# A change to a kernel

A Trainium2 kernel in raw Bass. Each change is traced through the code before it is run; then its result is given, and at the end why.

## The inputs

From the reference program:

~~~python
D_MODEL = 2048
BATCH = 1
SEQ = 256
DEPTH = 2
NORM_EPS = 1e-6
BLOCK = 128
LRU_WIDTH = 1024
LRU_BLOCKS = 8
LRU_BLOCK_DIM = LRU_WIDTH // LRU_BLOCKS
CONV_WIDTH = 4
LRU_C = 8.0
SWA_Q_HEADS = 16
SWA_KV_HEADS = 2
SWA_HEAD_DIM = 64
SWA_GROUP = SWA_Q_HEADS // SWA_KV_HEADS
SWA_WIDTH = SWA_Q_HEADS * SWA_HEAD_DIM
SWA_KV_WIDTH = SWA_KV_HEADS * SWA_HEAD_DIM
WINDOW = 128
EVEN_SPLITS = [LRU_WIDTH, LRU_WIDTH, SWA_WIDTH, SWA_KV_WIDTH, SWA_KV_WIDTH, SWA_WIDTH]
EVEN_IN = sum(EVEN_SPLITS)
EVEN_MIX = LRU_WIDTH + SWA_WIDTH
MLA_HEADS = 8
MLA_Q_RANK = 768
MLA_KV_RANK = 512
MLA_NOPE = 128
MLA_ROPE = 64
MLA_V = 128
MLA_WIDTH = MLA_HEADS * MLA_V
ROPE_THETA = 10000.0
DIFF_HEADS = 8
DIFF_QK = 64
DIFF_V = 2 * DIFF_QK
DIFF_QK_WIDTH = DIFF_HEADS * 2 * DIFF_QK
DIFF_WIDTH = DIFF_HEADS * DIFF_V
DIFF_LAYER_IDX = 1
DIFF_LAMBDA_INIT = 0.8 - 0.6 * math.exp(-0.3 * DIFF_LAYER_IDX)
ODD_IN = sum(ODD_SPLITS)
ODD_MIX = MLA_WIDTH + DIFF_WIDTH
GRID_W = 64
CTX_LEN = 256
def setup_inputs(seed=0):
    out = dict(first_inputs(seed))
    for name, value in second_inputs(seed + 1).items():
        if name != "x":
            out[name + "_2"] = value
    return out
def setup_inputs(seed=0):
    import zlib
    import numpy as np
    out = dict(_drawn_inputs(seed))
    spreads = {}
    factors = {'l0_gate_x_b': 8.0,
     'l0_gate_a_b': 8.0,
     'l0_sinks': 6.919,
     'l1_q_norm': 8.0,
     'l1_kv_norm': 8.0,
     'l1_lambda_q2': 4.414,
     'l1_lambda_k2': 3.03,
     'l1_subln': 4.736,
     'norm_w_2': 4.799,
     'final_norm_w_2': 2.816}
    for name, (base, spread) in spreads.items():
        noise = np.random.default_rng([zlib.crc32(name.encode()), seed]).standard_normal(out[name].shape)
        drawn = base * np.exp(spread * noise) if base else spread * noise
        out[name] = __import__('jax').numpy.asarray(drawn.astype(out[name].dtype))
    for name, factor in factors.items():
        out[name] = (out[name] * factor).astype(out[name].dtype)
    return out
~~~

## The kernel

This version passes the check below. Parts that the changes do not touch are left out, as marked.

~~~python
from contextlib import ExitStack
import numpy as np
import concourse.bass as bass
from concourse import mybir
F32 = mybir.dt.float32
F32R = mybir.dt.float32r
ALU = mybir.AluOpType
ACT = mybir.ActivationFunctionType
AX = mybir.AxisListType.X
ds = bass.ds
P = 128
T = 256
TT = T // P
H = T // 2 + 1
D = 2048
KT = D // P
EPS = 1e-6
N_PARAM, N_MISC = (1, 6, 8), 7
RING = 4
SLOT = 1152
LRU_W = 1024
SWA_Q, SWA_KV, SWA_D = 1024, 128, 64
C_K = 2 * LRU_W + SWA_Q
C_V = C_K + SWA_KV
C_G = C_V + SWA_KV
# ... lines 26 to 40 left out
COUNT = {s: n for s, n, _ in STAGES}
PIECES = {s: p for s, _, p in STAGES}
BANKS = {"diff": (0, 1, 2, 3), "mla": (2, 3, 0, 4, 1), "ret": (0, 2, 1, 3, 4), "conv": (0, 1, 2, 3)}
BANKS = {s: BANKS.get(s, (0, 1)) for s, _, _ in STAGES}
PAIRS = {"lru": ((0, 1), (2, 3)), "swa": ((2, 3), (0, 1)), "cq": ((2, 3), (0, 1)), "four": ((2, 3), (0, 1)),
# ... lines 46 to 49 left out
for _s, _n, _p in STAGES:
# ... lines 51 to 53 left out
ADA_RING, ADA_N, ADA_K = 4, 512, D // P
_units = [("lru", 2, (4, 5, 5)), ("lru", 3, (4, 5, 5))] + [("swa", i, (1, 5, 6)) for i in range(4)]
_units += [("out0", i, range(8)) for i in (1, 2, 3)]
# ... lines 57 to 71 stand in the diff
LOOPS = {s: [(i, i + 1) for i in range(COUNT[s])] for s in ("lru", "swa", "out0", "cq", "diff", "mla", "out1", "four",
                                                                "out2", "out3")}
# ... lines 74 to 76 left out
ADA_B, G_Q, G_KV, G_SUB, C_X = (1, 0), (1, 96), (1, 102), (1, 106), (1, 107)
CONV3_W, C_CTX, G_FIN = (2, 0), (2, 96), (2, 112)
# ... lines 79 to 84 left out
    before = np.where(j > i, 0.0, NEG).astype(f)
# ... lines 86 to 99 left out
    cos64, sin64 = tables((pos[None, :] * freq[:, None]).astype(f))
    rot = rotation(32)
    rot[64:, 64:] = rot[:64, :64]
    first = np.concatenate([ident, band, full, np.concatenate([cos64, cos64], 0),
                            np.concatenate([sin64, sin64], 0), rot], 1)
    inv = (f(10000.0) ** (-np.arange(32, dtype=f) / f(32))).astype(f)
    row = (np.arange(T) // 64).astype(f)
# ... lines 107 to 125 left out
    return np.ascontiguousarray(first, dtype=f), np.ascontiguousarray(second, dtype=f)
def build(nc, d, out, stop_after=None):
    ctx = ExitStack()
    with ctx:
        phase = [ctx]
        def sb(name, shape, dt=F32):
            return phase[0].enter_context(nc.sbuf_tensor(name, shape, dt))
        sems = {}
        def sem(name):
            sems[name] = ctx.enter_context(nc.semaphore(name))
            return sems[name]
        w_raw = sb("w_raw", [P, RING, SLOT])
        w_hi = sb("w_hi", [P, RING, SLOT], F32R)
        w_lo = sb("w_lo", [P, RING, SLOT], F32R)
        x = sb("x_res", [P, TT, D])
        act = sb("act_hl", [P, KT, 2 * T], F32R)
        y = sb("y_mix", [P, 32 * T])
        yt = y[:, :].rearrange("p (k n) -> p k n", n=T)
        pc = sb("param_cols", [P, 3, P])
        ident = sb("ident", [P, P])
# ... lines 146 to 152 stand in the diff
        sinks = sb("sinks", [P, 16])
        nlam = sb("neg_lambda", [P, 2])
# ... lines 155 to 160 left out
        dif_stat = sb("diff_stat", [P, 3, 2 * TT])
        pa = ExitStack()
# ... lines 163 to 175 stand in the diff
        act2 = sb("act2_hl", [P, KT, 2 * T], F32R)
        const_b = sb("const_b", [P, 3588])
# ... lines 178 to 180 left out
        acc_x2 = sb("acc_x2", [P, ADA_N])
# ... lines 182 to 185 left out
        cos64 = const_a[:, 768:1024]
        sin64 = const_a[:, 1024:1280]
        rot64 = const_a[:, 1280:1408]
# ... lines 189 to 201 left out
        zt = y[:, 16 * T:16 * T + TT * CQ_COLS].rearrange("p (t n) -> p t n", t=TT)
# ... lines 203 to 208 stand in the diff
        weighted = y[:, 4 * T:8 * T].rearrange("p (t n) -> p t n", t=TT)
        PS = ctx.enter_context(nc.psum_tensor("banks", [P, 8, 512], F32))
        def bank(n):
            return PS[:, n, :]
        def half_of(b, n):
            return PS[:, b, n * T:(n + 1) * T]
# ... lines 215 to 223 left out
        s_w = [sem(f"weights_landed{k}") for k in range(RING)]
# ... lines 225 to 227 left out
        s_full = sem("proj_banks_full")
# ... lines 229 to 235 stand in the diff
        s_cb = sem("const_b_landed")
# ... lines 237 to 249 left out
        s_stw = sem("state_weights")
        s_n = {k: sem(f"norm_{k}") for k in ("sum", "mean", "root", "diag", "rows", "rows_sb", "psum", "tile", "hi", "lo")}
# ... lines 252 to 260 left out
        s_gbias = sem("gate_bias_landed")
        S = {}
        for stage, names in {
            "lru": ("conv", "gates", "gate", "tanh", "sig", "y"),
            "swa": ("keys", "gate", "scores", "max", "exp", "prob", "probT", "probT_sb", "o", "y"),
            "cq": ("squares", "mean", "root", "scaled", "turned", "hi", "lo", "rope_raw", "rot"),
            "diff": ("keys", "gate", "scores", "max", "exp", "prob", "probT", "probT_sb", "o", "sq", "mean", "root", "tok", "tokT", "y"),
            "mla": ("gate", "rot", "rope", "scores", "max", "exp", "prob", "probT", "probT_sb", "o", "y"),
# ... lines 269 to 276 left out
        last = order if stop_after is None else order[:order.index(stop_after) + 1]
# ... lines 278 to 303 left out
        NORM_BANKS = {0: 0, 1: 8, 3: 16, 4: 24, 5: 32}
# ... lines 305 to 308 left out
        def ada_steps(stage, first, i, p):
# ... lines 310 to 316 stand in the diff
                return [(ADA_K * (ADA_FOUR + n) + q, q) for q in steps.get(p, ())]
            if stage == "conv" and 1 <= first < 5:
                return [(ADA_K * (i - 1 + ADA_CONV) + q, q) for q in SIXTEENTHS.get(p, ())]
            return []
# ... lines 321 to 338 stand in the diff
        GROUPS["out2"] = GROUPS["out3"] = [(2 * q, 2) for q in range(8)] + [(KT + f, n) for f, n in FOURS]
        MIX0 = {"out0": 0, "out1": 4, "out2": 9, "out3": 21}
# ... lines 341 to 347 left out
        def _(sp):
            def x_chunk(c):
                part = slice(512 * c, 512 * c + 512)
                sp.dma_start(x[:, :, part], d["x"][0].rearrange("(t p) n -> p t n", p=P)[:, :, part]).then_inc(s_x[c], 16)
# ... lines 352 to 430 left out
            def load_ada(stage, i, a, k):
# ... lines 432 to 445 stand in the diff
                        g = PIECE0[stage] + PIECES[stage] * i + p
                        pieces = sources(stage, i, p)
                        if not isinstance(g, int) or g >= RING:
                            sp.wait_ge(s_lo, g - (RING - 1))
                        for dst, src in pieces:
                            sp.dma_start(dst(w_raw[:, p % RING, :]), src).then_inc(s_w[p % RING], 16)
                        if stage == "lru" and first == 0 and p < 3:
                            x_chunk(p + 1)
                        if stage == "lru" and first == 0 and 3 <= p < 6:
                            parameter_rows(p - 3)
                        for a, k in ada_steps(stage, first, i, p):
                            if stage == "ret" and first == 0 and k == 0:
                                sp.wait_ge(s_n["psum"], NORM_BANKS[3] + 8)
                            if stage == "four" and first == 1 and k == 0:
                                sp.wait_ge(S["ret"]["o"], COUNT["ret"])
# ... lines 461 to 464 left out
            if stop_after is None:
                for n, (first, end) in enumerate(STORES):
                    sp.wait_ge(s_first, n + 1)
                    sp.dma_start(out[0, 0:P, first:end], x[:, 0, first:end]).then_inc(s_out, 16)
# ... lines 469 to 471 left out
                sp.wait_ge(s_out, 16 * (len(STORES) + len(QUARTERS)))
# ... lines 473 to 482 left out
        lru_xc, lru_g, lru_gi, lru_gr, lru_r, lru_u, lru_sg = (
            scr_a[:, 518 + 512 * n:1030 + 512 * n] for n in range(7))
        gate_w = scr_a[:, 4102:4614].rearrange("p (b w n) -> p b w n", b=2, w=2)
# ... lines 486 to 491 stand in the diff
        dif_sq, dif_tok = view(scr_a[:, 2560:3072], 4, P), view(scr_a[:, 3072:3584], TT, T)
# ... lines 493 to 495 left out
        ret_qk, ret_tmp, _, _, ret_kc, ret_vc, ret_S, ret_D, ret_xi = (
# ... lines 497 to 505 left out
        gate_rows = scr_b[:, 2560:4608]
# ... lines 507 to 515 left out
        def pcol(which, n, width=1):
            tile, first = which
            return pc[:, tile, ds(first + n, width)]
# ... lines 519 to 559 left out
        def _(pool):
            nc.gpsimd.memset(y[:, 0:3 * P], 0.0)
            nc.gpsimd.memset(ones[:, :], 1.0).then_inc(s_set, 1)
            pool.wait_ge(s_used, 2)
            pool.dma_start(sinks[:, :], d["l0_sinks"].partition_broadcast(P)).then_inc(s_misc, 16)
            pool.dma_start(lg[:, :], d["ret_decay_logit_2"].rearrange("o a h -> (o a h)").partition_broadcast(P))\
                .then_inc(s_misc, 16)
            for n, name in enumerate(("l1_lambda_q1", "l1_lambda_k1", "l1_lambda_q2", "l1_lambda_k2")):
                pool.dma_start(lam_rows[:, n, :], d[name].partition_broadcast(P)).then_inc(s_misc, 16)
            gx = d["l0_gate_x_w"].rearrange("b k n -> k b n")
            ga = d["l0_gate_a_w"].rearrange("b k n -> k b n")
            def gates(i):
                pool.dma_start(gate_w[:, :, 0, :], gx[:, ds(2 * i, 2), :]).then_inc(s_gw, 16)
# ... lines 573 to 578 stand in the diff
            if wanted("ret"):
                pool.wait_ge(S["cq"]["lo"], 4)
                for n in range(CTX_PARTS):
                    pool.wait_ge(s_used, pieces_before("diff", 1) + 4 * n)
                    t, part = n // 4, slice(512 * (n % 4), 512 * (n % 4) + 512)
                    pool.dma_start(ctx_sb[:, t, part], d["ctx_2"][0, t * P:(t + 1) * P, part]).then_inc(s_ctx, 16)
                pool.wait_ge(s_yl, MIX0["out1"] + len(GROUPS["out1"]))
# ... lines 586 to 591 stand in the diff
                pool.wait_ge(s_cb, 16)
# ... lines 593 to 595 left out
                pool.dma_start(gate_rows, d["ada_b_2"][0, 2 * D:3 * D].partition_broadcast(P)).then_inc(s_gbias, 16)
# ... lines 597 to 602 left out
            if wanted("conv"):
                pool.wait_ge(s_n["lo"], NORM_BANKS[5] + 8)
                pool.dma_start(gate_rows, d["ada_b_2"][1, 2 * D:3 * D].partition_broadcast(P)).then_inc(s_gbias, 16)
            if wanted("out3"):
                pool.wait_ge(s_yl, MIX0["out3"] + len(GROUPS["out3"]))
                pool.dma_start(gain_bc, d["final_norm_w_2"].partition_broadcast(P)).then_inc(s_gain, 16)
        @block.scalar
        def _(sc):
            def split(stage):
                def run(i, hook, first=0):
                    for p in range(PIECES[stage]):
                        g = pieces_before(stage, i) + p
                        landed(sc, stage, i, p)
                        if not isinstance(g, int) or g >= RING:
                            sc.wait_ge(s_used, g - (RING - 1))
                        for dst, src in layouts(stage, i, p):
                            last = nc.scalar.activation(dst(w_hi[:, p % RING, :]), src(w_raw[:, p % RING, :]), ACT.Copy)
                        last.then_inc(s_hi, 1)
                        hook(p)
                return run
            def copy(dst, src, **k):
                return nc.scalar.activation(dst, src, ACT.Copy, **k)
# ... lines 625 to 630 left out
            def turned_high(k, n):
                pair, b = TURN_ORDER[k][n], turned_bank(k, n)
                gains = G_L0 if k == 0 else G_L1
                sc.wait_ge(s_n["psum"], NORM_BANKS[k] + n + 1)
# ... lines 635 to 754 left out
            def cq(p, i):
# ... lines 756 to 759 left out
                for t in range(TT):
                    full(sc, "cq", i, 1 + t)
                    z, r = pair_bank("cq", i, t), stat[:, 3, t:t + 1]
                    for first, end, row in CQ_PARTS[i]:
                        nc.scalar.activation(y[:, 512 * t + first:512 * t + end], z[:, first:end], ACT.Square, scale=r,
                                             accum_out=cq_stat[:, row, t:t + 1])
# ... lines 766 to 771 left out
            def cq_end(p, i=2):
# ... lines 773 to 779 left out
                def highs(tiles):
                    for kt in tiles:
                        last = copy(cn[:, kt, 0:T], latent_half(kt), scale=latent_gain(kt))
                    last.then_inc(s["hi"], 1)
# ... lines 784 to 786 left out
                if p == 8:
# ... lines 788 to 794 stand in the diff
                if p == 2:
                    sc.wait_ge(s["y"], i + 1)
                    full(sc, "diff", i, 1)
                    copy(at_q, bank(A), scale=64 ** -0.5).then_inc(s_free, 1)
                    full(sc, "diff", i, 2)
                    copy(at_k, bank(B)).then_inc(s_free, 1)
                    full(sc, "diff", i, 3)
                    copy(at_v[:, 0:T], half_of(C, 0), scale=stat[:, 3, 0:1])
                    nc.scalar.activation(at_g[:, 0:T], half_of(C, 1), ACT.Silu, scale=stat[:, 3, 0:1]).then_inc(s_free, 1)
# ... lines 804 to 806 left out
                    copy(at_v[:, T:2 * T], half_of(3, 0), scale=stat[:, 3, 1:2]).then_inc(s_free, 1)
# ... lines 808 to 929 left out
            def decay_ready():
# ... lines 931 to 938 stand in the diff
                        **{p: [lambda p=p: norm_hi(k, dst, (p + 1,), bias)] for p in (3, 4, 5, 6)}}
            def after_out(k, sums, bias):
                return norm_steps([root_table, sums, lambda: norm_root(k)], k, act, bias)
            def shift(cols, first):
                return lambda f: cols[:, first + f:first + f + 1]
# ... lines 944 to 948 left out
            def context_scale(t):
                if t == 0:
                    sc.wait_ge(s_croot, 1)
                return copy(ctx_sb[:, t, :], ctx_sb[:, t, :], scale=stat[:, 3, t:t + 1])
            def context_tile(b):
# ... lines 954 to 961 stand in the diff
                                                scale=modc[:, 0, f:f + 1], bias=ada_c[:, f:f + 1])
                last.then_inc(s_n["tile"], 1)
                nc.scalar.drain()
                copy(act2[:, 2 * b:2 * b + 2, 0:T], tmp).then_inc(s_n["hi"], 1)
            def weighted_squares(i, t):
                return nc.scalar.activation(weighted[:, t, :], weighted[:, t, :], ACT.Square,
                                            accum_out=parts[:, TT + t, ds(i, 1)])
# ... lines 969 to 973 left out
            def second_block():
# ... lines 975 to 977 left out
                for t in range(TT):
                    sc.wait_ge(s_free, bank_count("out1", n, t + 1))
                    nc.scalar.activation(junk[:, 512 * t:512 * t + 512], x[:, t, ds(out_cols(n), 512)], ACT.Square,
                                         accum_out=parts[:, t, n:n + 1])
# ... lines 982 to 988 left out
            def step(post, n, i):
                return lambda: post(n, i)
# ... lines 991 to 1044 left out
            if wanted("out1"):
                n = COUNT["mla"] - 1
                post1, _ = out_sums("out1")
                def out1_and_context(p, i):
# ... lines 1049 to 1061 left out
                    at = {(1, 6): 0, (1, 7): 1, (2, 0): 2, (2, 1): 3, (2, 2): 4, (2, 3): 5, (2, 4): 6, (2, 6): 7}
                    if (i, p) in at:
                        context_tile(at[i, p])
                stage_loop(sc, "out1", split("out1"), out1_and_context, placed({
# ... lines 1066 to 1068 left out
                    3: [step(mla, 4, n)],
                    5: [step(mla, 6, n)],
# ... lines 1071 to 1077 stand in the diff
                    if p == 5:
                        sc.wait_ge(S["ret"]["y"], COUNT["ret"] + 1)
# ... lines 1080 to 1100 left out
            if wanted("out3"):
# ... lines 1102 to 1111 left out
                for t in range(TT):
                    sc.wait_ge(s_added, COUNT["out2"] + n + t + 2)
                    nc.scalar.activation(junk[:, 512 * t:512 * t + 512], x[:, t, ds(out_cols(n), 512)], ACT.Square,
                                         accum_out=parts[:, t, n:n + 1]).then_inc(s_n["sum"], 1)
# ... lines 1116 to 1118 left out
                    if t == 0:
                        for first, end in STORES:
                            copy(x[:, 0, first:end], gained[:, 0, first:end], scale=stat[:, 3, 0:1]).then_inc(s_first, 1)
                        nc.scalar.drain()
                for q, (first, end) in enumerate(QUARTERS[2:]):
                    copy(x[:, 1, first:end], gained[:, 1, first:end], scale=stat[:, 3, 1:2]).then_inc(s_third, 1)
# ... lines 1125 to 1128 left out
        def _(ve):
            drain = nc.vector.drain
# ... lines 1131 to 1164 stand in the diff
                        g = pieces_before(stage, i) + p
                        ve.wait_ge(s_hi, g + 1)
                        for dst, src in layouts(stage, i, p):
                            last = tt(dst(w_lo[:, p % RING, :]), src(w_raw[:, p % RING, :]),
                                      dst(w_hi[:, p % RING, :]).bitcast(F32), ALU.subtract)
# ... lines 1170 to 1179 stand in the diff
                total, mean, near, r = (stat[:, row, 0:n] for row in range(4))
                ve.wait_ge(s_n["sum"], SUMS[k] + 1)
# ... lines 1182 to 1184 left out
                if k == 4:
# ... lines 1186 to 1189 left out
                    stt(mean[:, TT:], mean[:, 0:TT], EPS, mean[:, TT:], ALU.mult, ALU.add).then_inc(s_n["mean"], 1)
                else:
                    ts(mean, total, 1.0 / D, EPS, ALU.mult, ALU.add).then_inc(s_n["mean"], 1)
# ... lines 1193 to 1265 left out
            def norm_steps(first, *args):
                return {2: [first], 3: [lambda: normed(*args, (4,))], 4: [lambda: normed(*args, (5,))],
                        5: [lambda: normed(*args, (6,))], 6: [lambda: normed(*args, (7,)), drain]}
# ... lines 1269 to 1394 left out
            def cq_end(p, i=2):
# ... lines 1396 to 1415 left out
                def lows(group, tiles):
                    ve.wait_ge(s["hi"], group)
# ... lines 1418 to 1420 left out
                    last.then_inc(s["lo"], 1)
# ... lines 1422 to 1427 left out
                if p == 13:
# ... lines 1429 to 1435 stand in the diff
                s = S["diff"]
                if p == 2:
                    drain()
                    ve.wait_ge(s_free, bank_count("diff", i, 2))
# ... lines 1440 to 1593 left out
                ve.sem_inc(S["conv"][name], 1)
            def none(p, i):
                pass
            def step(post, n, i):
                return lambda: post(n, i)
# ... lines 1599 to 1695 left out
                add_by_tile("out2")
# ... lines 1697 to 1793 left out
                split("conv")(0, placed(norm_steps(last_block, *norm5)))
# ... lines 1795 to 1797 left out
            if wanted("out3"):
# ... lines 1799 to 1830 left out
                for first, end in QUARTERS[:2]:
                    ts(x[:, 1, first:end], gained[:, 1, first:end], stat[:, 3, 1:2], None, ALU.mult).then_inc(s_second, 1)
        @block.tensor
        def _(te):
            mm = nc.tensor.matmul
            HIGHS, LOWS, ALL = (True, False), (False, True), (True, True)
            def features(out, slot, c, a, kt, start, stop, which=ALL):
                hi, lo = w_hi[:, slot, c:c + P], w_lo[:, slot, c:c + P]
                r = None
                if which[0]:
                    mm(out, hi, a[:, kt, 0:T], start=start, stop=False, skip_group_check=True)
                    r = mm(out, hi, a[:, kt, T:2 * T], start=False, stop=False, skip_group_check=True)
                if which[1]:
                    r = mm(out, lo, a[:, kt, 0:T], start=False, stop=stop, skip_group_check=True)
                return r
            def tokens(out, slot, c, n, a, kt, t, start, stop, which=ALL):
                return tokens_of(out, w_hi[:, slot, c:c + n], w_lo[:, slot, c:c + n], a, kt, t, start, stop, which)
            def tokens_of(out, hi, lo, a, kt, t, start, stop, which=ALL):
                ah, al = a[:, kt, t * P:(t + 1) * P], a[:, kt, T + t * P:T + (t + 1) * P]
                r = None
                if which[0]:
                    mm(out, ah, hi, start=start, stop=False, skip_group_check=True)
                    r = mm(out, al, hi, start=False, stop=False, skip_group_check=True)
                if which[1]:
                    r = mm(out, ah, lo, start=False, stop=stop, skip_group_check=True)
                return r
# ... lines 1857 to 1877 left out
            def half(b, n):
                return PS[:, b, n * T:(n + 1) * T]
# ... lines 1880 to 1888 left out
            def products(stage, i, p, which, tiles):
# ... lines 1890 to 1952 left out
                if stage == "mla":
# ... lines 1954 to 1961 left out
                    if p < 6:
                        if p == 4 and which[0]:
                            enter(stage, i, 2)
                        for t in range(2):
                            kt = CQ_T + 2 * (p - 4) + t
                            st, sp_ = p == 4 and t == 0, p == 5 and t == 1
                            for h in range(2):
                                r = features(half(C, h), slot, t * 512 + h * 256, cn, kt, st and h == 0, sp_, which)
                            hi, lo = (w[:, slot, t * 512:(t + 1) * 512].rearrange("p (h n) -> p h n", h=2)[:, :, P:2 * P]
                                      for w in (w_hi, w_lo))
                            for k in range(TT):
                                r = tokens_of(half(3, k), hi, lo, cn, kt, k, st and k == 0, sp_, which)
                        return r
# ... lines 1975 to 1983 left out
                if stage == "ret":
# ... lines 1985 to 1999 left out
                    for k in range(TT):
                        if fresh:
                            enter(stage, i, 4 + k)
                        r = tokens(PS[:, 3 + k, 0:384], slot, 128, 384, act2, p, k, first, last, which)
                        if last and k == 0:
                            filled(r)
                    return r
                blocks = [w[:, slot, 0:1024].rearrange("p (a b n) -> p b a n", a=2, b=2) for w in (w_hi, w_lo)]
                for b in range(4):
                    if fresh:
                        enter(stage, i, 1 + b)
                    hi, lo = (w[:, 1 - b // 2, :, :] for w in blocks)
                    r = tokens_of(bank(b), hi, lo, act, p, b % 2, first, last, which)
# ... lines 2013 to 2031 stand in the diff
                    by_tile = (stage, first) in TILES_APART
                    whole = PIECES[stage] - (RING if by_tile else 0)
# ... lines 2034 to 2041 stand in the diff
                        for k in range(TT):
# ... lines 2043 to 2165 left out
            def cq_end(p, i=2):
# ... lines 2167 to 2176 left out
                if p == 9:
                    te.wait_ge(s["lo"], 2)
# ... lines 2179 to 2185 stand in the diff
                if p == 2:
                    te.wait_ge(s_free, all_left("diff", i))
# ... lines 2188 to 2196 left out
                if p == 10:
                    te.wait_ge(s["probT_sb"], i + 1)
                    v, t2 = halves(at_v), view(dif_t, 2, 384)
                    for h in range(2):
                        at = slice(h * P, (h + 1) * P)
# ... lines 2202 to 2212 left out
            def mla(p, i):
# ... lines 2214 to 2221 left out
                if p == 1:
# ... lines 2223 to 2229 left out
                    for h, (rq, rk) in enumerate(ropes):
                        for lo, hi, q0, keys in parts:
                            r = mm(PS[:, 5 + h, lo:hi], rq[:, q0:q0 + P], rk[:, 0:keys], start=False, stop=True,
                                   skip_group_check=True)
# ... lines 2234 to 2244 left out
            def ret(p, i):
                s = S["ret"]
                if p == 1:
# ... lines 2248 to 2250 left out
                    for n in range(2):
                        for t in range(TT):
                            r = mm(half(6, n), kc[:, 2 * n + t, :], vc[:, t, :], start=t == 0, stop=t == TT - 1,
                                   skip_group_check=True)
# ... lines 2255 to 2261 stand in the diff
                    r.then_inc(s["scores"], 1)
                if p == 7:
# ... lines 2264 to 2267 left out
                    for t in range(TT):
                        at = slice(t * P, (t + 1) * P)
# ... lines 2270 to 2345 left out
            def step(post, n, i):
                return lambda: post(n, i)
# ... lines 2348 to 2375 left out
            if wanted("out1"):
                n = COUNT["mla"] - 1
                def context_pairs(p, i):
                    if i == 1 and p >= 4:
                        context_pair(p - 4)
# ... lines 2381 to 2392 stand in the diff
            if wanted("four"):
# ... lines 2394 to 2398 left out
            if wanted("conv"):
                def first_columns():
                    te.wait_ge(s_added, COUNT["out2"] - 1)
                    te.wait_ge(s_acol, ADA_CONV)
                norm(5, x, first_columns, lambda: te.wait_ge(s_added, COUNT["out2"] + 1))
# ... lines 2404 to 2412 left out
def kernel(**inputs):
    import concourse.bacc as bacc
    from concourse.bass_utils import run_bass_kernel_spmd
# ... lines 2416 to 2421 stand in the diff
    out = nc.dram_tensor("out_0", (1, T, D), F32, kind="ExternalOutput").ap()
# ... lines 2423 to 2425 left out
~~~

## The check

Each version is built for the chip and then run in the instruction-level simulator with its race detector on. The run must end, and the outputs must be finite and agree with the reference within bounds. A version can fail by a data race, a semaphore race, a deadlock, NaN or inf, wrong values, a read of memory that it has not written, or a refusal by the build. The simulator fills memory that was never written with NaN and refuses most reads of bytes that still belong to an earlier tile.

## Change 1, to the kernel above

~~~diff
--- before.py
+++ after.py
@@ -57,15 +57,12 @@
 _units += [("cq", i, range(8)) for i in (1, 2)] + [("diff", i, (0, 1, 2, 3, 4, 9, 10, 11, 12, 13)) for i in range(4)]
 _units += [("mla", i, (4, 5, 5, 6, 6, 7)) for i in (1, 2, 3)]
 _units += [("out1", 0, (1, 4, 5, 7)), ("out1", 1, range(8))]
-ADA_AT, ADA_SUM = {}, {}
+ADA_AT = {}
 _where = [(s, i, p) for s, i, ps in _units for p in ps]
 for _n, _at in enumerate(_where):
     ADA_AT[_at] = ADA_AT.get(_at, ()) + (_n,)
-_first = [(s, i) for s in ("lru", "kv", "swa", "out0", "cq", "diff", "mla", "out1") for i in range(COUNT[s])]
-for _n in range(8):
-    _s, _i, _p = _where[ADA_K * (_n + 1) - 1]
-    ADA_SUM[_first[_first.index((_s, _i)) + 1]] = _n
 SIXTEENTHS = {2: (0,), 3: (1, 2), 4: (3,), 5: (4, 5), **{p: (p,) for p in range(6, 16)}}
+LATE_STEPS = {p: (2 * p - 16, 2 * p - 15) for p in range(8, 16)}
 FIRST_STEPS = {p: (p - 2,) for p in range(2, 8)}
 OTHER_STEPS = {**{p: (p + 6,) for p in range(6)}, 6: (12, 13), 7: (14, 15)}
 ADA_RET, ADA_FOUR, ADA_CONV, ADA_END = 8, 16, 20, 24
@@ -146,7 +143,10 @@
         ones = sb("ones", [P, P])
         ada_x = sb("ada_x", [P, 96])
         ada_c = sb("ada_c", [P, 32])
-        silu_c = sb("silu_c", [P, 2, KT])
+        silu_c = sb("silu_c", [P, KT])
+        ada_parts = sb("ada_parts", [P, 2, 4, 4])
+        ada_sums = sb("ada_sums", [P, 2, 4])
+        ada_products = sb("ada_products", [P, 1])
         modc = sb("mod_cols", [P, 3, KT])
         lg = sb("log_gamma", [P, 2 * RET_H])
         state_w = sb("state_w", [P, RET_H, 4])
@@ -163,13 +163,11 @@
         phase[0] = pa
         const_a = sb("const_a", [P, 1408])
         ada_ring = sb("ada_ring", [P, ADA_RING, ADA_N])
-        acc_x = sb("acc_x", [P, 2, ADA_N])
-        acc_c = sb("acc_c", [P, 2, ADA_N])
+        cond_rows = sb("cond_rows", [P, 2, D])
         root_row = sb("root_row", [P, T])
         cn = sb("c_norm", [P, CQ_T + CKV_T, 2 * T], F32R)
-        k_raw = sb("k_rope_raw", [P, T])
         k_rot = sb("k_rope", [P, T])
-        scr_a = sb("scr_a", [P, 4864])
+        scr_a = sb("scr_a", [P, 4616])
         pa.close()
         pb = ExitStack()
         phase[0] = pb
@@ -203,6 +201,7 @@
         ctx_sb = y[:, 16 * T:32 * T].rearrange("p (t n) -> p t n", t=TT)
         ada_ring2 = y[:, 16 * T:24 * T].rearrange("p (r n) -> p r n", r=ADA_RING)
         ada_ring3 = const_b[:, 1536:3584].rearrange("p (r n) -> p r n", r=ADA_RING)
+        cond_row2 = y[:, 24 * T:32 * T]
         gain_bc = y[:, 8 * T:16 * T]
         junk = y[:, 0:8 * T]
         gained = ctx_sb
@@ -229,7 +228,8 @@
         s_free = sem("proj_banks_free")
         s_aw = [sem(f"ada_landed{k}") for k in range(ADA_RING)]
         s_au = sem("ada_piece_used")
-        s_aps = sem("ada_cols_in_psum")
+        s_aps = sem("ada_rows_in_psum")
+        s_cond = sem("condition_rows_landed")
         s_acol = sem("ada_cols_read")
         s_gw = sem("gate_w_landed")
         s_fno = sem("fno_landed")
@@ -310,7 +310,7 @@
             if (stage, first, p) in ADA_AT:
                 return [(a, a % ADA_K) for a in ADA_AT[stage, first, p]]
             if stage == "ret":
-                return [(ADA_K * (i + ADA_RET) + q, q) for q in SIXTEENTHS.get(p, ())]
+                return [(ADA_K * (i + ADA_RET) + q, q) for q in (SIXTEENTHS if first else LATE_STEPS).get(p, ())]
             if stage == "four" and first >= 1 or stage == "out2" and first == 0 and p < 8:
                 n = (i - 1) // 2 if stage == "four" else 3
                 steps = FIRST_STEPS if stage == "four" and i % 2 else OTHER_STEPS
@@ -321,18 +321,11 @@
         def ada_ring_of(stage):
             return {"ret": ada_ring2, "four": ada_ring3, "out2": ada_ring3, "conv": ada_ring3}.get(stage, ada_ring)
         def ada_group(stage, first, i):
-            if (stage, first) in ADA_SUM:
-                n = ADA_SUM[stage, first]
-                at = (7, 10, 13) if stage == "diff" else (6, 3, 6) if stage == "cq" else (7, 5, 7)
-                return n, 4 * n, at[0], acc_x[:, n % 2, :], acc_c[:, n % 2, :], at[1], at[2], None
-            if stage == "ret" and first > 0 or stage == "four" and first == 0:
-                n = i - 1 if stage == "ret" else COUNT["ret"] - 1
-                return n + ADA_RET, 4 * n + 48, 7, acc_x2, None, 0, 2, None
             if stage == "four" and first in (3, 5, 7) or stage == "out2" and first == 1:
                 n = (i - 3) // 2 if stage == "four" else 3
-                return n + ADA_FOUR, None, 7, acc_x2, None, 1, 2, 3 - n
+                return n + ADA_FOUR, 1, 2, 3 - n
             if stage == "conv" and 2 <= first < 6:
-                return i - 2 + ADA_CONV, None, 7, acc_x2, None, 0, 2, i - 2
+                return i - 2 + ADA_CONV, 0, 2, i - 2
             return None
         FOURS = [(4 * q, 4) for q in range(4)]
         GROUPS = {"out0": FOURS, "out1": [FOURS[0], FOURS[2], FOURS[3], (4, 2), (6, 2)]}
@@ -432,14 +425,14 @@
                 if not isinstance(a, int) or a >= ADA_RING:
                     sp.wait_ge(s_au, a - (ADA_RING - 1))
                 layer = 1 if stage in ("ret", "conv") else 0
-                if stage in ("four", "out2"):
-                    first = 3 * D - ADA_N * (a // ADA_K - ADA_FOUR + 1)
+                if stage in ("four", "out2", "conv"):
+                    first = (i - 1) * ADA_N + 2 * D if layer else 3 * D - ADA_N * (a // ADA_K - ADA_FOUR + 1)
+                    w = d["ada_w_2"].rearrange("l (t p) n -> p l t n", p=P)[:, layer, k, ds(first, ADA_N)]
                 else:
-                    first = {"ret": i * ADA_N, "conv": (i - 1) * ADA_N + 2 * D}
-                    first = first[stage] if stage in first else a // ADA_K * ADA_N
-                w = d["ada_w_2"].rearrange("l (t p) n -> p l t n", p=P)
-                sp.dma_start(ada_ring_of(stage)[:, k % ADA_RING, :], w[:, layer, k, ds(first, ADA_N)])\
-                    .then_inc(s_aw[k % ADA_RING], 16)
+                    first = (i if layer else a // ADA_K) * ADA_N + k // ADA_RING * P
+                    q = k % ADA_RING
+                    w = d["ada_turned"][layer, ds(first, P), q * ADA_N:(q + 1) * ADA_N]
+                sp.dma_start(ada_ring_of(stage)[:, k % ADA_RING, :], w).then_inc(s_aw[k % ADA_RING], 16)
             def unit(stage):
                 def load(i, hook, first=0):
                     for p in range(PIECES[stage]):
@@ -486,6 +479,7 @@
         swa_q, swa_g = scr_a[:, 0:512], scr_a[:, 512:1024]
         swa_k, swa_v = scr_a[:, 1024:1280], view(scr_a[:, 1280:1408], TT, 64)
         swa_vT = scr_a[:, 2944:3200]
+        k_raw = scr_a[:, 4352:4608]
         swa_s, swa_t = scr_a[:, 1408:2944], scr_a[:, 2944:4480]
         at_q, at_k, at_v, at_g = (scr_a[:, 512 * n:512 * n + 512] for n in range(4))
         dif_s, dif_t = scr_a[:, 2048:3584], scr_a[:, 3584:4352]
@@ -573,6 +567,8 @@
                 pool.dma_start(gate_w[:, :, 1, :], ga[:, ds(2 * i, 2), :]).then_inc(s_gw, 16)
             gates(0)
             pool.dma_start(const_a[:, :], d["const_a"][:, P:]).then_inc(s_misc, 16)
+            pool.dma_start(cond_rows[:, 0, :], d["c_2"][0].partition_broadcast(P)).then_inc(s_cond, 16)
+            pool.dma_start(cond_rows[:, 1, :], d["c_ctx_2"].partition_broadcast(P)).then_inc(s_cond, 16)
             with pool.Fori(1, COUNT["lru"]) as i:
                 pool.wait_ge(S["lru"]["gates"], i)
                 gates(i)
@@ -586,6 +582,8 @@
                 pool.dma_start(gain_bc, d["final_norm_gain"].partition_broadcast(P)).then_inc(s_gain, 16)
                 pool.wait_ge(s_acol, ADA_RET)
                 pool.dma_start(const_b[:, :], d["const_b"]).then_inc(s_cb, 16)
+                pool.wait_ge(s_n["psum"], NORM_BANKS[3] + 8)
+                pool.dma_start(cond_row2, d["c_2"][0].partition_broadcast(P)).then_inc(s_cond, 16)
             if wanted("four"):
                 f = d["fno_w_2"].rearrange("o g (c p) n -> p (o g) c n", p=P)
                 back = d["fno_w_back"].rearrange("g (c p) n -> p g c n", p=P)
@@ -788,7 +786,7 @@
                     highs(range(4, 8))
                 if p == 11:
                     sc.wait_ge(s["turned"], 2)
-                    copy(k_raw[:, :], half_of(5, 0)).then_inc(s["rope_raw"], 1)
+                    copy(k_raw, half_of(5, 0)).then_inc(s["rope_raw"], 1)
                     highs(range(8, 10))
             def diff(p, i):
                 s = S["diff"]
@@ -931,8 +929,13 @@
                 sc.wait_ge(s_pc, 5)
             def conditions():
                 sc.wait_ge(s_pc, 4)
-                nc.scalar.activation(silu_c[:, 0, :], pc[:, 1, C_X[1]:C_X[1] + KT], ACT.Silu)
-                nc.scalar.activation(silu_c[:, 1, :], pc[:, 2, C_CTX[1]:C_CTX[1] + KT], ACT.Silu)
+                nc.scalar.activation(silu_c[:, :], pc[:, 1, C_X[1]:C_X[1] + KT], ACT.Silu)
+                sc.wait_ge(s_cond, 32)
+                for c in range(2):
+                    nc.scalar.activation(cond_rows[:, c, :], cond_rows[:, c, :], ACT.Silu)
+            def second_conditions():
+                sc.wait_ge(s_cond, 48)
+                nc.scalar.activation(cond_row2, cond_row2, ACT.Silu)
             def norm_steps(first, *args):
                 k, dst, bias = args
                 return {2: [*first, lambda: norm_hi(k, dst, range(4), bias)],
@@ -954,8 +957,6 @@
                 tmp = halves(norm_scratch(3)[0][:, b, :])
                 sc.wait_ge(s_n["psum"], NORM_BANKS[3] + b + 1)
                 sc.wait_ge(s_mgain, 1 if b < 6 else 2)
-                if b == 0:
-                    sc.wait_ge(s_aps, ADA_RET)
                 for h in range(2):
                     f = 2 * b + h
                     last = nc.scalar.activation(tmp[:, h, :], halves(context_bank(b))[:, h, :], ACT.Identity,
@@ -1071,7 +1072,7 @@
                     7: [y_ready("mla"), *mixes("out1", 4)]}))
             if wanted("ret"):
                 stage_loop(sc, "ret", split("ret"), ret, placed({
-                    **norm_steps([second_block], 4, act, shift(ada_x, 0)), 10: [decay_to_end], 14: [lambda: sc.wait_ge(s_stw, 2)]}))
+                    **norm_steps([second_block], 4, act, shift(ada_x, 0)), 7: [second_conditions], 10: [decay_to_end], 14: [lambda: sc.wait_ge(s_stw, 2)]}))
             if wanted("four"):
                 def four_and_mix(p, i):
                     four(p, i)
@@ -1131,34 +1132,40 @@
             tt = nc.vector.tensor_tensor
             stt = nc.vector.scalar_tensor_tensor
             ts = nc.vector.tensor_scalar
-            def ada_column(stage, group):
-                n, first, bank, _, c, _, _, row = group
-                ve.wait_ge(s_aps, n + 1)
-                if row is not None:
-                    ve.wait_ge(s_gbias, 32 if stage == "conv" else 16)
-                    rows = gate_rows[:, ds(row * ADA_N, ADA_N)]
-                    tt(rows, PS[:, bank, :], rows, ALU.add).then_inc(s_acol, 1)
-                    return
-                r = tt(ada_x[:, ds(first, 4)], PS[:, bank, 500:504], pcol(ADA_B, first, 4), ALU.add)
-                if c is not None:
-                    r = tt(ada_c[:, ds(first, 4)], PS[:, bank, 504:508], pcol(ADA_B, first, 4), ALU.add)
-                r.then_inc(s_acol, 1)
-            def ada_step(stage, a, k):
-                if stage in ("ret", "four", "out2", "conv"):
-                    sums = ((0, acc_x2[:, :]),)
-                else:
-                    n = a // ADA_K % 2
-                    sums = ((1, acc_c[:, n, :]), (0, acc_x[:, n, :]))
+            def ada_row(stage, group):
+                n, _, _, row = group
+                ve.wait_ge(s_aps, n - ADA_FOUR + 1)
+                ve.wait_ge(s_gbias, 32 if stage == "conv" else 16)
+                rows = gate_rows[:, ds(row * ADA_N, ADA_N)]
+                tt(rows, PS[:, 7, :], rows, ALU.add).then_inc(s_acol, 1)
+            def ada_step(stage, i, a, k):
                 ve.wait_ge(s_aw[k % ADA_RING], (a - k) * 4 + 16 * (k // ADA_RING + 1))
                 w = ada_ring_of(stage)[:, k % ADA_RING, :]
-                for c, acc in sums:
-                    cond = silu_c[:, c, k:k + 1]
+                if stage in ("four", "out2", "conv"):
+                    cond = silu_c[:, k:k + 1]
                     if k == 0:
-                        last = ts(acc, w, cond, None, ALU.mult)
+                        ts(acc_x2[:, :], w, cond, None, ALU.mult).then_inc(s_au, 1)
                     else:
-                        last = stt(acc, w, cond, acc, ALU.mult, ALU.add)
+                        stt(acc_x2[:, :], w, cond, acc_x2[:, :], ALU.mult, ALU.add).then_inc(s_au, 1)
+                    drain()
+                    return
+                q, n = k % ADA_RING, 1 if stage == "ret" else 2
+                part = slice(q * ADA_N, (q + 1) * ADA_N)
+                for c in range(n):
+                    row = cond_row2[:, part] if stage == "ret" else cond_rows[:, c, part]
+                    last = stt(ada_products[:, :].broadcast_to([P, ADA_N]), w, 1.0, row, ALU.mult, ALU.mult,
+                               accum_out=ada_parts[:, c, k // ADA_RING, q:q + 1])
                 last.then_inc(s_au, 1)
-                drain()
+                if k < ADA_K - 1:
+                    return
+                drain()
+                for c in range(n):
+                    nc.vector.tensor_reduce(ada_sums[:, c, :], ada_parts[:, c, :, :], AX, ALU.add)
+                drain()
+                first = i * 4 + 48 if stage == "ret" else a // ADA_K * 4
+                for c in range(n):
+                    r = tt((ada_x, ada_c)[c][:, ds(first, 4)], ada_sums[:, c, :], pcol(ADA_B, first, 4), ALU.add)
+                drain().then_inc(s_acol, 1)
             def split(stage):
                 def run(i, hook, first=0):
                     for p in range(PIECES[stage]):
@@ -1170,10 +1177,10 @@
                         last.then_inc(s_lo, 1)
                         hook(p)
                         group = ada_group(stage, first, i)
-                        if group and p == group[6]:
-                            ada_column(stage, group)
+                        if group and p == group[2]:
+                            ada_row(stage, group)
                         for a, k in ada_steps(stage, first, i, p):
-                            ada_step(stage, a, k)
+                            ada_step(stage, i, a, k)
                 return run
             def root(k):
                 n = root_columns(k)
@@ -1429,7 +1436,7 @@
                     ve.wait_ge(s["rot"], 1)
                     rot = at_q[:, 0:T]
                     tt(rot, half_of(6, 0), sin64, ALU.mult)
-                    tt(k_rot[:, :], k_raw[:, :], cos64, ALU.mult)
+                    tt(k_rot[:, :], k_raw, cos64, ALU.mult)
                     drain()
                     tt(k_rot[:, :], k_rot[:, :], rot, ALU.add).then_inc(s["lo"], 1)
             def diff(p, i):
@@ -2013,19 +2020,9 @@
                     if last and b < 3:
                         filled(r)
                 return r
-            def ada_sums(group):
-                n, _, bank, x_sum, c_sum, _, _, row = group
-                te.wait_ge(s_au, ADA_K * (n + 1))
-                if row is not None:
-                    mm(PS[:, bank, :], ones[:, :], x_sum[:, :], start=True, stop=True, skip_group_check=True)\
-                        .then_inc(s_aps, 1)
-                    return
-                for c, acc in enumerate((x_sum, c_sum) if c_sum is not None else (x_sum,)):
-                    for b in range(4):
-                        at = 500 + 4 * c + b
-                        last = mm(PS[:, bank, at:at + 1], acc[:, b * P:(b + 1) * P], ones[:, 0:1], start=True, stop=True,
-                                  skip_group_check=True)
-                last.then_inc(s_aps, 1)
+            def ada_row(group):
+                te.wait_ge(s_au, ADA_K * (group[0] + 1))
+                mm(PS[:, 7, :], ones[:, :], acc_x2[:, :], start=True, stop=True, skip_group_check=True).then_inc(s_aps, 1)
             def run(stage):
                 def unit(i, hook, first=0):
                     group = ada_group(stage, first, i)
@@ -2034,8 +2031,8 @@
                     for p in range(whole):
                         if isinstance(i, int) and i == 0:
                             inputs_ready(stage, p)
-                        if group and p == group[5]:
-                            ada_sums(group)
+                        if group and p == group[1]:
+                            ada_row(group)
                         project(stage, i, p).then_inc(s_used, 1)
                         hook(p)
                     if by_tile:
@@ -2179,7 +2176,7 @@
                     turned((10, 8, 9))
                 if p == 11:
                     te.wait_ge(s["rope_raw"], 1)
-                    mm(half(6, 0), rot64, k_raw[:, :], start=True, stop=True, skip_group_check=True).then_inc(s["rot"], 1)
+                    mm(half(6, 0), rot64, k_raw, start=True, stop=True, skip_group_check=True).then_inc(s["rot"], 1)
             def diff(p, i):
                 s = S["diff"]
                 q, k = halves(at_q), halves(at_k)
@@ -2255,7 +2252,6 @@
                     r.then_inc(s["state"], 1)
                 if p == 5:
                     te.wait_ge(s["rope"], i + 1)
-                    te.wait_ge(s_acol, i + ADA_RET + 1)
                     for j in range(TT):
                         r = mm(half(7, j), ret_qk[:, T + j * P:T + (j + 1) * P], ret_qk[:, 0:T], start=True, stop=True,
                                skip_group_check=True)
@@ -2381,12 +2377,11 @@
                     if i == 2 and p < 4:
                         context_pair(p + 4)
                 stage_loop(te, "out1", run("out1"), context_pairs, placed({
-                    0: [lambda: te.wait_ge(s_acol, 6), step(mla, 0, n)], 1: [step(mla, 1, n)], 3: [step(mla, 4, n)],
+                    0: [step(mla, 0, n)], 1: [step(mla, 1, n)], 3: [step(mla, 4, n)],
                     5: [step(mla, 6, n)]}))
             if wanted("ret"):
                 def first_columns():
                     te.wait_ge(s_free, all_left("out1", 2))
-                    te.wait_ge(s_acol, ADA_RET)
                     te.wait_ge(s_n["tile"], NORM_TILES[3] + 8)
                 norm(4, x, first_columns, lambda: te.wait_ge(s_free, BANK0["ret"]))
                 stage_loop(te, "ret", run("ret"), ret, placed({15: [lambda: te.wait_ge(s_cb, 16)]}))
@@ -2416,6 +2411,7 @@
     nc = bacc.Bacc("TRN2", target_bir_lowering=False, num_devices=1)
     arrays = {name: np.ascontiguousarray(inputs[name]) for name in _INS}
     arrays["const_a"], arrays["const_b"] = constants()
+    arrays["ada_turned"] = np.ascontiguousarray(inputs["ada_w_2"][:, :, 0:2 * D].transpose(0, 2, 1))
     arrays["fno_w_back"] = np.ascontiguousarray(np.roll(inputs["fno_w_2"][0, :, ::-1, :], 1, axis=1))
     drams = {name: nc.dram_tensor(f"in_{name}", a.shape, mybir.dt.from_np(a.dtype), kind="ExternalInput").ap()
              for name, a in arrays.items()}
~~~

### Trace

**Step 1. The hunks in order.**
- Tables: `ADA_SUM` and `_first` go, `LATE_STEPS` is added.
- Globals: `silu_c` shrinks to [P, KT]; `ada_parts`, `ada_sums` and `ada_products` are new.
- Phase pa: `acc_x`, `acc_c` and `k_raw` go, `cond_rows` [P,2,2048] comes, `scr_a` goes from 4864 to 4616.
- `cond_row2` names `y[:, 24T:32T]`; semaphore `s_cond` is new.
- `ada_steps` and `ada_group`: ret unit 0 uses late steps; only the bank-7 rows of four/out2/conv remain as groups.
- SP: column weights come from `ada_turned`.
- `k_raw` becomes `scr_a[:, 4352:4608]`.
- Pool: three condition DMAs.
- Scalar: Silu on the rows, `second_conditions`, and the `s_aps` wait in `context_tile` goes.
- Vector: `ada_row` and a new `ada_step`.
- Tensor: column sums go, with three `s_acol` waits.
- Host: `ada_turned`.

**Step 2. Is the arithmetic of the turned layout right?** The load takes rows `first = group*512 + k//4*128`, 128 of them, and columns `q*512:(q+1)*512` with q = k%4. At k=0 that is block 0, slice 0; k=6 is block 1, slice 2; k=15 is block 3, slice 3. Partition is output column, free is input index. The product with `cond_rows[:, c, part]` sums into `ada_parts[:, c, k // ADA_RING, q:q+1]`. The reduce over the last axis leaves 4 blocks, added into `ds(first, 4)` with first = 4·group, or 4i+48 for ret, the same columns as before. The largest ret row is 7·512+384+128 = 4096 = 2D, the extent of `ada_turned`. Values agree.

**Step 3. Are the new vector operands legal and ordered?** The `scalar_tensor_tensor` reads two SBUF tensors from partition 0 and writes a [P,1] tile broadcast with step 0. Consecutive instructions overwrite `ada_products`, which nothing reads. The Trainium skill, on the Vector engine, has the next operation start only after the pipe empties but warns that this does not cover a read after write. The read after write here is `ada_parts` into the reduce, then `ada_sums` into the add. Both have a `drain()` in front, and `drain().then_inc(s_acol, 1)` closes the group. Whether the builder takes a step-0 destination is not stated; a residual doubt.

**Step 4. Ring counts.** `s_aw` is waited at `(a - k) * 4 + 16 * (k // ADA_RING + 1)`: for a=0, 16; for a=127, 448+64 = 512, which is 32 loads of 16 per slot. `s_au` rises once per step, on the second condition's instruction, so both reads of a slot precede its reuse at `a - 3`. `LATE_STEPS` gives p=8: 0,1 through p=15: 14,15, sixteen in all. At p=10 SP wants s_au ≥ 130 for a=133; the vector's p=8 steps make it 130 without needing later pieces. No cycle.

**Step 5. Can `conditions` hang or run late?** Pool's condition DMAs stand behind `pool.wait_ge(s_used, 2)`. `conditions` already waits `s_pc` 4, and parameter rows load only at lru pieces 3 to 5, so scalar splits of pieces 0 and 1 are past by then. Its exact placement is left out. Two DMAs share `s_cond`, but the wait is for the full 32, and the third is issued only behind Pool's waits for `s_acol` 8 and `NORM_BANKS[3] + 8`, which are met by work that follows this wait. The vector's first use, lru unit 2 piece 4, follows `s_hi` from later scalar work, as the old `silu_c` did.

**Step 6. `cond_row2`.** It covers the upper half of `ctx_sb`. Pool waits `NORM_BANKS[3] + 8` = 24, so all eight context banks are transposed out of it. `ada_ring2` ends at 24T, `gain_bc` at 16T. The scalar's Silu is in the hook of piece 7, ahead of the piece 8 split; the vector waits that piece's `s_hi` before step 0. Four's mix may later use tiles 24 and up, after ret's last step by the piece chain. Pool reaches the DMA after `s_acol` 8, which comes from out1 unit 1, so piece 7 of ret does not starve.

**Step 7. Does dropping `sc.wait_ge(s_aps, ADA_RET)` expose the ring or `cond_rows`?** `act2` aliases pa offsets 0 to 8192 floats: `const_a` 0–1408, the ring to 3456, `cond_rows` to 7552, `root_row` to 7808, then 384 of `cn`. `_where` has 6+12+24+16+40+18+4+8 = 128 entries, so the last step is out1 unit 1 piece 7. The table entry `(1, 6): 0` must mean unit 2 in program time: the old sums for group 7 ran in unit 2 at piece 5, and the old wait could not pass in unit 1. At unit 2 piece 6 the scalar has passed `s_used >= g - 3`, so unit 2 piece 2 was consumed, which needed its `s_lo`, issued by the vector after the step and its drains. The ring and rows are dead, and `ada_c` is written. `s_mgain` orders the scales besides.

**Step 8. `const_b` now lands earlier.** `s_acol` 8 arrives in unit 1 rather than unit 2. Its bytes, 8192 to 11780, now lie inside `cn` (7808–12928). Tensor's last `cn` projection is in mla, and the vector at out1 unit 1 is several ring turns past it.

**Step 9. The removed `s_acol` waits.** All guarded a bank-7 read of column sums in PSUM. Those reads are gone. `first_columns` for norm 4 also ordered `ada_x`; the scalar's use still follows the vector's root work, later in its program. Conv's wait for 20 equals 8+8+4. `s_aps` now counts from zero, matching `n - ADA_FOUR + 1`.

**Step 10. `k_raw` in `scr_a`.** The scalar writes 4352:4608 at `cq_end` p=11, before the tensor and vector read it. `dif_t` ends at 4352 and `rot` is 0:256. `swa_t` reaches 4480 but belongs to an earlier stage. `gate_w` ends at 4614, within 4616. The mla views are left out.

**Step 11. Space.** pa goes from 16256 to 17800 floats, 6176 bytes more. Printed globals: rings 13824, x 4096, act 8192, y 8192, pc 384, two squares 256, ada and modc 233, in all 35177; with pa 52977 floats, 211908 bytes. Against about 208 KiB that leaves about 900 bytes for `sinks`, `lg`, `state_w`, `neg_lambda`, `dif_stat` and the left-out statistics. The first five are small. The rest cannot be added up; the cut of `scr_a` to just above 4614 points to a fit made on purpose.

**Step 12. Weighing.** No race, hang or wrong index was found. The riskiest new access is `act2` written over `cond_rows`, closed by `sc.wait_ge(s_used, g - (RING - 1))` through `s_lo`. What remains is a build refusal over space or the step-0 destination, neither shown. The forecast is a pass.

Verdict before the run: it passes the check (chance of passing: 77 in 100).

### Result

The version was refused by the build.

~~~text
AssertionError: TensorScalarPtr output 0 (ada_products): the access pattern [[1, 128], [0, 512]] ([step, count] pairs, steps in elements) names some elements more than once. No semaphore wait can go between two writes of one instruction, and bass does not define which of them stays (an accumulating DMA loses additions). Name each element once, or split the instruction into several, each waiting for the one before to complete.
  line 1129, in build: @block.vector
  line 1722, in _: split("lru")(i, lambda p: lru(p, i - 1), i)
  line 1183, in run: ada_step(stage, i, a, k)
  line 1156, in ada_step: last = stt(ada_products[:, :].broadcast_to([P, ADA_N]), w, 1.0, row, ALU.mult, ALU.mult,
~~~

## Trying a fix

The message says that the output `ada_products` has the pattern [[1, 128], [0, 512]]: 512 writes fall on one element per partition. The tile is [P, 1], and `ada_products[:, :].broadcast_to([P, ADA_N])` gives it step 0; the change brought in both lines. The repair has to supply 512 distinct floats per condition. Step 11 leaves at most about 900 bytes, too few for a new 2048-byte tile. `w_raw` slot `p % RING` offers 1152 floats: once the split has subtracted, nobody reads it until SP reloads it behind `s_lo`. So the column steps go between the subtraction and the `s_lo` increment, with separate halves for the two conditions. The slot cannot be borrowed after `hook(p)`, since `s_lo` has released it by then. No other printed destination has step 0.

~~~diff
--- before.py
+++ after.py
@@ -147,5 +147,4 @@
         ada_parts = sb("ada_parts", [P, 2, 4, 4])
         ada_sums = sb("ada_sums", [P, 2, 4])
-        ada_products = sb("ada_products", [P, 1])
         modc = sb("mod_cols", [P, 3, KT])
         lg = sb("log_gamma", [P, 2 * RET_H])
@@ -1139,5 +1138,5 @@
                 rows = gate_rows[:, ds(row * ADA_N, ADA_N)]
                 tt(rows, PS[:, 7, :], rows, ALU.add).then_inc(s_acol, 1)
-            def ada_step(stage, i, a, k):
+            def ada_step(stage, i, a, k, spare=None):
                 ve.wait_ge(s_aw[k % ADA_RING], (a - k) * 4 + 16 * (k // ADA_RING + 1))
                 w = ada_ring_of(stage)[:, k % ADA_RING, :]
@@ -1154,10 +1153,10 @@
                 for c in range(n):
                     row = cond_row2[:, part] if stage == "ret" else cond_rows[:, c, part]
-                    last = stt(ada_products[:, :].broadcast_to([P, ADA_N]), w, 1.0, row, ALU.mult, ALU.mult,
+                    last = stt(spare[:, c * ADA_N:(c + 1) * ADA_N], w, 1.0, row, ALU.mult, ALU.mult,
                                accum_out=ada_parts[:, c, k // ADA_RING, q:q + 1])
                 last.then_inc(s_au, 1)
+                drain()
                 if k < ADA_K - 1:
                     return
-                drain()
                 for c in range(n):
                     nc.vector.tensor_reduce(ada_sums[:, c, :], ada_parts[:, c, :, :], AX, ALU.add)
@@ -1175,4 +1174,11 @@
                             last = tt(dst(w_lo[:, p % RING, :]), src(w_raw[:, p % RING, :]),
                                       dst(w_hi[:, p % RING, :]).bitcast(F32), ALU.subtract)
+                        steps = ada_steps(stage, first, i, p)
+                        if steps and stage not in ("four", "out2", "conv"):
+                            drain()
+                            for a, k in steps:
+                                ada_step(stage, i, a, k, w_raw[:, p % RING, :])
+                            steps = []
+                            last = drain()
                         last.then_inc(s_lo, 1)
                         hook(p)
@@ -1180,5 +1186,5 @@
                         if group and p == group[2]:
                             ada_row(stage, group)
-                        for a, k in ada_steps(stage, first, i, p):
+                        for a, k in steps:
                             ada_step(stage, i, a, k)
                 return run
~~~

Every product now has its own element, and the `s_lo` increment on a drain follows the last borrowed write, so SP's reload comes after it. SP needs only `s_lo` of g - 3 and earlier `s_au` counts to load the column pieces, so the delayed increment closes no cycle. No space is added. The risks are the increment carried by `drain()`, which the change already uses, the accumulator form, and faults in left-out lines that the refusal hid; a pass is likelier than not. Chance of passing: 66 in 100.

The patched version passed the check.

The run confirms that the build takes the new destination and that the counts and values hold; the patched version was not run on a chip. The patch cures the fault for the check. It holds back the `s_lo` increment and `hook(p)` of such a piece until its column steps are done. That no left-out line reads the borrowed slot in between rests on the run, not on the printed code. The forecast's "only" is false: `ret` also has `sp.wait_ge(s_n["psum"], NORM_BANKS[3] + 8)`, met by transposes before `ret`. Nor did the repair have to supply 512 floats for each condition: the last condition's products could go over `w` itself, since SP reloads that slot only behind `s_au`.

## Why change 1 failed

The rule comes from the message: an instruction's output must name each element once, because no semaphore wait can go between two writes of one instruction. That nothing reads `ada_products`, and that only `accum_out` is wanted, does not matter to it. Before the change the column steps wrote `acc_x` and `acc_c`, or `acc_x2` in `ret`, 512 floats wide, and the tensor engine did the summing, so each element was named once.

On a chip. The build refuses this version, so no program exists and nothing reaches a chip.

The trace in hindsight. Step 3 went wrong. It reached the operand, "writes a [P,1] tile broadcast with step 0", and left it as "a residual doubt"; step 12 then called the refusal "neither shown". It leaned on the fact that nothing reads `ada_products`, which does not make such an output legal, and nothing printed permitted one. The Trainium skill's DMA page warns of a destination that names an element more than once and advises naming each once; that row is about DMAs, and the message shows that the build holds this Vector instruction to the same rule.

Step 11's 211908 bytes recount correctly, and the space doubt was not what stopped the build. On the same partial sum a wide `ada_products` alone would give 213952 bytes, above about 208 KiB, which is why the patched version borrows bytes that are already allocated. The counts in steps 4 and 7 (512 and 128) hold on a recount.

To carry over. Write out the [step, count] pairs of every output that a change adds, a throwaway one beside an `accum_out` included: a pattern that names an element more than once, such as a step of 0 with a count above 1, is refused by the build even if nothing reads the tile. For a throwaway output, then check that a full-width scratch fits, or find bytes that are dead at that point.
